# A change to a kernel

A Trainium2 kernel in raw Bass. Each change is traced through the code before it is run; then its result is given, and at the end why.

## The inputs

From the reference program:

~~~python
D_MODEL = 2048
BATCH = 1
SEQ = 256
DEPTH = 1
MLA_HEADS = 8
MLA_Q_RANK = 512
MLA_KV_RANK = 256
MLA_NOPE_DIM = 128
MLA_ROPE_DIM = 64
MLA_QK_DIM = MLA_NOPE_DIM + MLA_ROPE_DIM
MLA_V_DIM = 128
MLA_WIDTH = MLA_HEADS * MLA_V_DIM
ROPE_THETA = 10000.0
Q_BLOCK = 128
NEG_INF = -1e30
GLA_HEADS = 4
GLA_VALUE_DIM = D_MODEL // 2
GLA_KEY_DIM = GLA_VALUE_DIM // 2
GLA_HEAD_K = GLA_KEY_DIM // GLA_HEADS
GLA_HEAD_V = GLA_VALUE_DIM // GLA_HEADS
GLA_GATE_RANK = 16
GLA_GATE_TAU = 16.0
GLA_CHUNK = 64
MIX_WIDTH = MLA_WIDTH + GLA_VALUE_DIM
IN_SPLITS = (MLA_Q_RANK, MLA_KV_RANK, MLA_ROPE_DIM,
             GLA_KEY_DIM, GLA_KEY_DIM, GLA_VALUE_DIM, GLA_GATE_RANK, GLA_VALUE_DIM)
IN_COLS = sum(IN_SPLITS)
D_FF = -(-8 * D_MODEL // (3 * 256)) * 256
N_MOD = 6
RMS_EPS = 1e-6
N_MEM = 256
NSA_HEADS = 16
NSA_GROUPS = 4
NSA_HPG = NSA_HEADS // NSA_GROUPS
HEAD_DIM = 64
NSA_WIDTH = NSA_HEADS * HEAD_DIM
KV_WIDTH = NSA_GROUPS * HEAD_DIM
CMP_LEN = 32
CMP_STRIDE = 16
def setup_inputs(seed=0):
    out = dict(first_inputs(seed))
    for name, value in second_inputs(seed + 1).items():
        if name != "x":
            out[name + "_2"] = value
    return out
def setup_inputs(seed=0):
    import zlib
    import numpy as np
    out = dict(_drawn_inputs(seed))
    spreads = {}
    factors = {'g_pre_mix': 2.747,
     'g_post_mix': 4.431,
     'g_q': 8.0,
     'g_kv': 7.691,
     'g_gla': 15.135,
     'g_pre_ffn': 4.171,
     'g_post_ffn': 18.768,
     'rel_bias_2': 2.868,
     'ln_mix_pre_2': 4.563,
     'ln_mix_post_2': 4.875,
     'ln_x_pre_2': 5.249,
     'ln_x_post_2': 14.878,
     'ln_mem_2': 3.442,
     'ln_ffn_pre_2': 3.566,
     'ln_ffn_post_2': 17.056,
     'cmp_pe_2': 24.174,
     'pool_scale_2': 5.413}
    for name, (base, spread) in spreads.items():
        noise = np.random.default_rng([zlib.crc32(name.encode()), seed]).standard_normal(out[name].shape)
        drawn = base * np.exp(spread * noise) if base else spread * noise
        out[name] = __import__('jax').numpy.asarray(drawn.astype(out[name].dtype))
    for name, factor in factors.items():
        out[name] = (out[name] * factor).astype(out[name].dtype)
    return out
~~~

## The kernel

This version passes the check below. Parts that the changes do not touch are left out, as marked.

~~~python
from contextlib import ExitStack, contextmanager
import numpy as np
import concourse.bass as bass
from concourse import mybir
F32 = mybir.dt.float32
F32R = mybir.dt.float32r
I32 = mybir.dt.int32
U32 = mybir.dt.uint32
ACT = mybir.ActivationFunctionType
ALU = mybir.AluOpType
AX = mybir.AxisListType
P = 128
SEQ, D, RB = 256, 2048, 2
KT = D // P
EPS = 1e-6
NEG = -1e30
MH, QR, KVR, NOPE, ROPE, VD = 8, 512, 256, 128, 64, 128
QKD = NOPE + ROPE
HALF = ROPE // 2
GH, GK, GV, CH = 4, 128, 256, 64
# ... lines 21 to 23 left out
Z_QG = Z_KR + ROPE
Z_KG = Z_QG + GKEY
# ... lines 26 to 30 left out
NH, NG, HD = 16, 4, 64
HPG = NH // NG
KVW = NG * HD
CL, CS, CHID = 32, 16, 128
NCMP = (SEQ - CL) // CS + 1
NCMP0 = (P - CL) // CS + 1
POOLW = (2, 4, 8, 16)
PG, PGW = 4, 256
Z2_KV = NH * HD
Z2_GL = Z2_KV + 6 * KVW
Z2_U = Z2_GL + 3 * NH
Z2_M = Z2_U + PG * PGW
# ... lines 43 to 45 left out
XH, XD = 4, 128
# ... lines 47 to 52 left out
C_ID, C_TRI, C_BLK, C_ONE, C_FLIP, C_MASK, C_INVF = 0, 128, 256, 384, 512, 640, 1024
# ... lines 54 to 80 left out
class Slabs:
# ... lines 82 to 99 left out
    def lins(self, ahead=0):
        return self.plus(self.lin + ahead, self.plin)
# ... lines 102 to 106 left out
class Chain:
    def __init__(self, eng, sem):
        self.eng, self.sem, self.n = eng, sem, 0
    def __call__(self, ins):
        self.n += 1
        ins.then_inc(self.sem, 1)
# ... lines 113 to 125 left out
def build(nc, A, out):
    ctx = ExitStack()
    with ctx:
        named = {}
        def S(name):
            if name not in named:
                named[name] = ctx.enter_context(nc.semaphore(name))
            return named[name]
        base = [-(-nc.sbuf_base // 64) * 64]
        def sb(name, shape, dt=F32):
            t = nc.alloc_sbuf_tensor_at(name, shape, dt, offset=base[0])
            base[0] += -(-4 * int(np.prod(shape[1:])) // 32) * 32
            return t
# ... lines 139 to 143 left out
        X = sb("X", [P, RB, D])
# ... lines 145 to 148 left out
        xkT = sb("xkT", [P, XH, SEQ])
# ... lines 150 to 154 left out
        CON = sb("CON", [P, CONST_W])
        vT = sb("vT", [P, P])
        bT = sb("bT", [P, P])
        modA = sb("modA", [P, 4, KT])
        gT = sb("gT", [P, KT])
        cT = sb("cT", [P, KT])
        nstat = sb("nstat", [P, len(NORMS), 3, RB])
        psq = sb("psq", [P, len(POST), RB, 4])
        eps = sb("eps", [P, 1])
# ... lines 164 to 170 stand in the diff
        posf = sb("posf", [P, RB])
        assert base[0] <= nc.sbuf_usable_end, (base[0], nc.sbuf_usable_end)
        Z = at("Z", [P, RB, ZW], zb)
        Z2 = at("Z2", [P, RB, Z2W], zb)
        ROWB = at("ROWB", [P, RB, D], zb)
        MEM = at("MEM", [P, RB, D], zb + 4 * 4096)
        HROW = at("HROW", [P, RB, 512], zb + 4 * 4096)
        SIL = at("SIL", [P, RB, 512], zb + 4 * 5120)
        JUNK = at("JUNK", [P, D], zb + 4 * 8192)
        TMP = at("TMP", [P, 2, 512], zb + 4 * 10240)
        HTh = at("HTh", [P, 4, SEQ], zb + 4 * 11264, F32R)
        HTl = at("HTl", [P, 4, SEQ], zb + 4 * 12288, F32R)
        ACC = at("ACC", [P, D], zb + 4 * 13408)
# ... lines 184 to 190 left out
        PB = [ctx.enter_context(nc.psum_tensor(f"bank{b}", [P, 512], F32)) for b in range(8)]
        ident = CON[:, C_ID:C_ID + P]
# ... lines 193 to 229 left out
        REL = at("REL", [P, NH, SEQ], misc)
# ... lines 231 to 233 left out
        peT = at("peT", [2 * HD, 2, CS], misc + 4 * 4224)
        perow = at("perow", [2 * CS, 2 * HD], misc + 4 * 4288)
        hidT = at("hidT", [CHID, 2, NG * NCMP], misc + 4 * 4480)
        onehot = at("onehot", [BUCKETS, SEQ], zb + 4 * 11264)
        rb16 = at("rb16", [NH, BUCKETS], zb + 4 * 11520)
        rbT = at("rbT", [BUCKETS, NH], zb + 4 * 11552)
        relrow = sb("relrow", [NH, REL_W])
# ... lines 241 to 251 stand in the diff
        xpT = at("xpT", [P, 2, 512], xt0 + 4 * 2048)
        rel_d = nc.dram_tensor("rel_scratch", [NH, P, REL_W], F32, kind="Internal").ap()
        def kview(w, rows):
            return w.rearrange("(t p) n -> p t n", p=P)
        W = {k: kview(A[k], None) for k in (
            "w_ada", "w_in", "w_uq", "w_uk", "w_uv", "w_out", "w_ffn_gate", "w_ffn_up", "w_ffn_down", "w_in_2",
            "w_br_attn_2", "w_br_pool_2", "w_mix_out_2", "w_xq_2", "w_xkv_2", "w_xo_2", "w_gate_2", "w_up_2",
# ... lines 259 to 261 left out
        slab_done, hi_made, slab_used, chunk_out = S("slab_done"), S("hi_made"), S("slab_used"), S("chunk_out")
        landed = [S(f"slab_landed{k}") for k in range(4)]
        @block.sync
        def _(sp):
            st = Slabs()
            def slab(src, parts, linear=True):
# ... lines 268 to 276 left out
                sp.dma_start(dst, src).then_inc(landed[r % 4], 16)
                st.next(linear)
            def ada(v, k):
                slab(W["w_ada"][:, k, v * D:(v + 1) * D], (D,), False)
            def cols(w, s, c0, width):
                slab(W[w][:, 4 * s:4 * s + 4, c0:c0 + width], (4, width))
            def load(name, dst, src, **how):
                sp.dma_start(dst, src, **how).then_inc(S(name), 16)
# ... lines 285 to 292 left out
            load("vec_in", BROW[0:96, :], A["b_ada"].rearrange("(t p) -> t p", p=P))
            load("vec_in", BROW[96:112, :], A["g_post_mix"].rearrange("(t p) -> t p", p=P))
            load("vec_in", BROW[112:128, :], A["g_post_ffn"].rearrange("(t p) -> t p", p=P))
            load("pos_in", posi[:, :], A["positions"].rearrange("(r p) -> p r", p=P), allow_slow_non_contiguous=True)
# ... lines 297 to 311 stand in the diff
                    for s in range(4):
                        slab(W["w_in"][:, 4 * s:4 * s + 4, bass.ds(i * (4 * ZC) + c * ZC, ZC)], (4, ZC))
                        slab(W["w_ada"][:, 4 * c + s, bass.ds(i * D + 2 * D, D)], (D,), False)
            cols("w_uq", 0, 0, 512)
# ... lines 316 to 330 left out
            def ffn(gate, up, down):
                def part(w, j):
                    for s in range(4):
                        src = bass.ds(j * 512, 512) if st.i is not None else slice(j * 512, j * 512 + 512)
                        slab(W[w][:, 4 * s:4 * s + 4, src], (4, 512))
                def part_down(j):
                    for n in range(4):
                        src = bass.ds(j * 4, 4) if st.i is not None else slice(j * 4, j * 4 + 4)
# ... lines 339 to 365 left out
            sp.wait_ge(S("nsa_o"), 3 * NH * RB)
# ... lines 367 to 390 left out
        def _(act):
            st = Slabs()
            def f(out_, in_, func, name, **kw):
                act.activation(out_, in_, func, **kw).then_inc(S(name), 1)
            def hi(width=2048):
                act.wait_ge(landed[st.raw % 4], st.landed())
                if st.lin >= 2:
                    act.wait_ge(slab_used, st.lins(-1))
                act.activation(wh[:, st.lin % 2, 0:width], raw[:, st.raw % 4, 0:width], ACT.Copy).then_inc(hi_made, 1)
                st.next()
            def skip(n=1):
                for _ in range(n):
                    st.next(False)
# ... lines 404 to 429 left out
            def turn_hi(name, dst, k0=0, gain=None):
                for b in range(TURN_N[name]):
# ... lines 432 to 439 left out
                    if name in GAINED:
                        act.wait_ge(S("gained"), GAIN0[name] + b + 1)
                        src = TMP[:, g % 2, :]
                    else:
                        act.wait_ge(S("turned"), g + 1)
                        src = PB[4 + g % 2][:, :]
                    f(dst[:, k0 + 2 * b:k0 + 2 * b + 2, :].rearrange("p t n -> p (t n)"), src, ACT.Copy, "turn_hi")
            def chunk_evac(c, dst, width, scale=1.0, done=None, it=None):
                act.wait_ge(slab_used, done)
                for r in range(RB):
                    act.activation(dst(r), PB[2 * (c % 2) + r][:, 0:width], ACT.Copy, scale=scale).then_inc(chunk_out, 1)
            act.wait_ge(S("vec_out"), 2)
            f(cT[:, :], vT[:, V_C:V_C + 16], ACT.Silu, "c_gated")
            act.wait_ge(S("mem_in"), 16)
            act.wait_ge(S("zeroed"), 2)
# ... lines 455 to 471 stand in the diff
            norm_rows("x", lambda r: X[:, r, :], lambda r: ROWB[:, r, :])
            chunk_evac(1, lambda r: xv[:, r, :], 512, done=8)
            turn_hi("x", XTh)
            hi()
            with act.Fori(0, 2) as i, st.loop(i, 2, 32, 16):
                for c in range(4):
                    for s in range(3):
                        skip()
# ... lines 480 to 482 left out
                    act.wait_ge(slab_used, st.lins(-1))
                    for r in range(RB):
                        act.activation(Z[:, r, bass.ds(i * (4 * ZC) + c * ZC, ZC)],
                                       PB[2 * (c % 2) + r][:, 0:ZC], ACT.Copy).then_inc(chunk_out, 1)
# ... lines 487 to 516 left out
            for h in range(GH):
                act.wait_ge(S("gla_o"), h + 1)
                for r in range(RB):
                    if h + r:
                        act.wait_ge(S("gla_sq"), RB * h + r)
                    f(JUNK[:, 0:GV], PB[h][:, GV * r:GV * r + GV], ACT.Square, "gla_sq",
                      accum_out=gst[:, 0, h, r:r + 1])
# ... lines 524 to 538 left out
            for b in range(4):
                if b == 1:
                    hi()
                act.wait_ge(S("kT_made"), b + 1) if b < 3 else act.wait_ge(slab_used, st.lins(-1))
                f(kTn[b // 2][:, 2 * (b % 2):2 * (b % 2) + 2, :].rearrange("p h n -> p (h n)"),
                  PB[(4, 5, 6, 7)[b]][:, :], ACT.Copy, "kT_out")
            for c in range(2):
                act.wait_ge(S("v_made"), c + 1) if c == 0 else act.wait_ge(slab_used, st.lins())
                for r in range(RB):
                    act.activation(vrow[:, r, 512 * c:512 * c + 512], PB[2 * ((CHUNK0["uv"] + c) % 2) + r][:, :],
                                   ACT.Copy).then_inc(chunk_out, 1)
# ... lines 550 to 581 left out
            def ffn(k, pre, added, more, gain=None):
# ... lines 583 to 586 left out
                def chunk(j):
                    for _ in range(4):
                        hi()
                    act.wait_ge(slab_used, st.lins(-1))
                    if not isinstance(j, int) or k or j:
                        act.wait_ge(S("h_made"), j * RB + b0)
                    for r in range(RB):
                        act.activation(SIL[:, r, :], PB[r][:, :], ACT.Silu).then_inc(S("silu_out"), 1)
                    for _ in range(3):
                        hi()
                def hidden_hi(j):
                    for b in range(2):
                        act.wait_ge(S("h_turned"), j * 2 + (b0 + b + 1))
                        act.activation(HTh[:, 2 * b:2 * b + 2, :].rearrange("p t n -> p (t n)"), PB[4 + b][:, :],
                                       ACT.Copy).then_inc(S("hid_hi"), 1)
# ... lines 602 to 623 left out
            for c0, width in Z2_PARTS:
                with act.Fori(0, Z2N // 2) as i, st.loop(i, Z2N // 2, 8, 8):
                    for c in range(2):
# ... lines 627 to 629 left out
                        act.wait_ge(slab_used, st.lins(-1))
                        for r in range(RB):
                            act.activation(Z2[:, r, bass.ds(i * (2 * width) + (c0 + c * width), width)],
                                           PB[2 * (c % 2) + r][:, 0:width], ACT.Copy).then_inc(chunk_out, 1)
# ... lines 634 to 639 left out
            f(vc[:, :, :].rearrange("p g n -> p (g n)"), PB[7][0:NCMP, 0:NG * HD], ACT.Copy, "kc_out")
            for k in range(8):
                act.wait_ge(S("nq_turned"), k + 1)
                f(QT[:, 2 * k:2 * k + 2, :].rearrange("p h n -> p (h n)"), PB[4 + k % 4][0:HD, :], ACT.Copy, "nq_out",
                  scale=HD ** -0.5)
            for k in range(4):
                act.wait_ge(S("nk_turned"), k + 1)
# ... lines 647 to 663 stand in the diff
                    if u >= 2:
                        act.wait_ge(S("n_pv"), u - 1)
                    f(pT[:, u % 2, 0:nb * P], PB[4 + u % 2][:, 0:nb * P], ACT.Copy, "npT_out")
            for r in range(RB):
                f(Z2[:, r, Z2_M:Z2W], Z2[:, r, Z2_M:Z2W], ACT.Sigmoid, "merge_gated")
# ... lines 669 to 696 left out
            for h in range(XH + 1):
                if h < XH:
                    act.wait_ge(S("x_maxed"), h + 1)
                    for r in range(RB):
                        if h >= 2:
                            act.wait_ge(S("xp_turned"), h - 1)
                        f(xp[:, h % 2, SEQ * r:SEQ * r + SEQ], PB[h % 2][:, SEQ * r:SEQ * r + SEQ], ACT.Exp, "x_exped",
                          bias=mst[:, h % 4, 0, r:r + 1], accum_out=mst[:, h % 4, 1, r:r + 1])
# ... lines 705 to 719 left out
        def _(pe):
# ... lines 721 to 734 left out
            def slab_mm(banks, kts, width, first, last, lhs=None):
                hi_t, lo_t = lhs or (XTh, XTl)
                pe.wait_ge(slab_done, st.raws(1))
                n = len(kts)
                w = [t[:, st.lin % 2, 0:n * width].rearrange("p (t n) -> p t n", t=n) for t in (wh, wl)]
                for r in range(RB):
                    for q, k in enumerate(kts):
                        rows = slice(P * r, P * r + P)
                        out_ = PB[banks[r]][:, 0:width]
                        pe.matmul(out_, hi_t[:, k, rows], w[0][:, q, :], start=first and q == 0, stop=False)
                        pe.matmul(out_, hi_t[:, k, rows], w[1][:, q, :], start=False, stop=False)
                        mm = pe.matmul(out_, lo_t[:, k, rows], w[0][:, q, :], start=False, stop=last and q == n - 1)
                mm.then_inc(slab_used, 1)
                st.next()
            def chunk(c, kts, width, skip=0, free=None):
                if free is not None:
                    pe.wait_ge(chunk_out, free)
                elif c >= 2:
                    pe.wait_ge(chunk_out, RB * (c - 1))
                n = len(kts) // 4
                for s in range(n):
                    slab_mm((2 * (c % 2), 2 * (c % 2) + 1), kts[4 * s:4 * s + 4], width, s == 0, s == n - 1)
                    for _ in range(skip):
                        st.next(False)
            ALL = list(range(KT))
            def mod_sum(v):
                pe.wait_ge(slab_done, st.raws())
                if v:
                    pe.wait_ge(S("mod_ready"), v)
# ... lines 764 to 778 left out
            pe.transpose(PB[0][:, 0:126], VROW[0:126, :], ident[0:126, 0:126]).then_inc(S("vec_turned"), 1)
            pe.transpose(PB[1][:, 0:P], BROW[:, :], ident).then_inc(S("vec_turned"), 1)
            pe.wait_ge(S("rel_bias_in"), 32)
            pe.transpose(PB[2][0:BUCKETS, 0:NH], rb16[:, :], ident[0:NH, 0:NH]).then_inc(S("rel_turned"), 1)
            pe.wait_ge(S("rel_turned_out"), 1)
            pe.matmul(PB[3][0:NH, 0:SEQ], rbT[:, :], onehot[:, :], start=True, stop=True).then_inc(S("rel_made"), 1)
# ... lines 785 to 794 stand in the diff
                    for r in range(RB):
                        h = 2 * b + k
                        mm = pe.transpose(PB[6 + b][:, SEQ * k + P * r:SEQ * k + P * r + P], HROW[:, r, XD * h:XD * h + XD],
                                          ident)
# ... lines 799 to 806 stand in the diff
            turned_ready("x")
            with pe.Fori(0, 2) as i, st.loop(i, 2, 32, 16):
                for c in range(4):
                    chunk(c, ALL, ZC, skip=1, free=i * 8 + (RB * (c + 1) if c else RB))
                pe.wait_ge(slab_done, st.raws())
                pe.wait_ge(S("mod_ready"), i + 2)
                for k in range(KT):
# ... lines 814 to 839 left out
            for b in range(4):
                c0 = (Z_QG, Z_KG)[b % 2]
# ... lines 842 to 858 left out
            for m in range(3 * GH):
                h, n = m // 3, m % 3
                rows = slice(CH * (n % 2), CH * (n % 2) + CH)
                bank, half = (6 + h // 2, h % 2) if n == 1 else (h, n // 2)
# ... lines 863 to 889 left out
            for b in range(4):
                for k in range(2):
                    h = 2 * b + k
                    o = PB[4 + b][:, SEQ * k:SEQ * k + SEQ]
                    for t in range(2):
                        cols = slice(NOPE * h, NOPE * h + NOPE)
# ... lines 896 to 902 left out
            for c in range(2):
                n = CHUNK0["uv"] + c
                pe.wait_ge(chunk_out, RB * (n - 1))
                for r in range(RB):
                    o, rows = PB[2 * (n % 2) + r][:, :], slice(P * r, P * r + P)
                    for t in range(2):
                        cols = slice(512 * c, 512 * c + 512)
# ... lines 910 to 921 left out
            for t in range(MH + 3):
# ... lines 923 to 931 left out
                if 0 <= h < MH:
# ... lines 933 to 935 left out
                    for r in range(RB):
                        nk = P * (r + 1)
# ... lines 938 to 1012 left out
            pe.wait_ge(S("mod_ready"), 6)
# ... lines 1014 to 1023 left out
            pe.transpose(PB[6][:, 0:2 * CS], perow[:, :], ident[0:2 * CS, 0:2 * CS]).then_inc(S("pe_turned"), 1)
            for b in range(4):
                for k in range(2):
                    for r in range(RB):
                        c0 = Z2_KV + KVW * (b // 2) + HD * (2 * (b % 2) + k)
                        cols = slice(SEQ * k + P * r, SEQ * k + P * r + P)
# ... lines 1030 to 1040 left out
            pe.matmul(PB[6][0:HD, 0:NG * NCMP], w2s[:, 0, :], hidT[:, 0, :], start=True, stop=True).then_inc(S("kc_done"), 1)
# ... lines 1042 to 1046 left out
            for k in range(8):
                if k >= 4:
                    pe.wait_ge(S("nq_out"), k - 3)
                for q in range(2):
                    for r in range(RB):
                        h = 2 * k + q
                        mm = pe.transpose(PB[4 + k % 4][0:HD, SEQ * q + P * r:SEQ * q + P * r + P],
                                          Z2[:, r, HD * h:HD * h + HD], ident)
                mm.then_inc(S("nq_turned"), 1)
            for g in range(NG):
                for b in range(2):
                    for r in range(RB):
                        c0 = Z2_KV + KVW * (2 + 2 * b) + HD * g
                        mm = pe.transpose(PB[g][0:HD, SEQ * b + P * r:SEQ * b + P * r + P], Z2[:, r, c0:c0 + HD], ident)
# ... lines 1061 to 1068 stand in the diff
                    pe.wait_ge(S("n_exped"), 3 * (u + 1))
# ... lines 1070 to 1078 stand in the diff
                    h, r = u // 2, u % 2
                    g, nk, n_c = h // HPG, P * (r + 1), (NCMP0, NCMP)[r]
                    if u >= 2:
                        pe.wait_ge(S("n_added"), u - 1)
                    q = QT[:, h, P * r:P * r + P]
                    for b in range(2):
                        pe.matmul(PB[u % 2][:, nk * b:nk * b + nk], q, KT2[:, g, b, 0:nk], start=True, stop=True)
                    if u >= 2:
# ... lines 1087 to 1093 stand in the diff
                    pe.wait_ge(S("npT_out"), u + 1)
                    pe.wait_ge(S("n_cT"), u + 1)
                    if u >= 2:
                        pe.wait_ge(S("nsa_o"), 3 * (u - 1))
                    for b in range(2):
                        for k in range(r + 1):
                            c0 = Z2_KV + KVW * (3 + 2 * b) + HD * g
# ... lines 1101 to 1106 left out
            pe.wait_ge(S("nsa_o"), 3 * NH * RB)
            for m in range(2 * PG):
                g, t = m // 2, m % 2
                c0 = Z2_U + PGW * g + P * t
# ... lines 1111 to 1116 left out
            for g in range(PG):
                pe.wait_ge(S("pool_lo"), g + 1)
                for q in range(2):
                    o, cols = PB[4 + g][:, SEQ * q:SEQ * q + SEQ], slice(P * q, P * q + P)
                    for t in range(2):
                        pe.matmul(o, w[0][:, g, t, cols], XTh[:, 2 * g + t, :], start=t == 0, stop=False)
                        pe.matmul(o, w[0][:, g, t, cols], XTl[:, 2 * g + t, :], start=False, stop=False)
                        mm = pe.matmul(o, w[1][:, g, t, cols], XTh[:, 2 * g + t, :], start=False, stop=t == 1)
                mm.then_inc(S("pool_lin") if g < PG - 1 else slab_used, 1)
            st.next()
            pe.wait_ge(S("pool_lo"), 2 * PG)
# ... lines 1128 to 1139 stand in the diff
                chunk(CHUNK0["mix"] + c, ALL, 512)
            turn("xq", lambda r, k: ROWB[:, r, P * k:P * k + P], lambda: pe.wait_ge(S("normed"), RB * 7))
            turned_ready("xq")
            chunk(CHUNK0["xq"], ALL, 512)
            pe.wait_ge(chunk_out, RB * CHUNK0["xo"])
# ... lines 1145 to 1185 left out
        def _(dve):
            st = Slabs()
            link = Chain(dve, S("dve_step"))
            def tt(out_, a, b, op):
                return dve.tensor_tensor(out_, a, b, op)
            def lo(width=2048):
                dve.wait_ge(hi_made, st.lins(1))
                tt(wl[:, st.lin % 2, 0:width], raw[:, st.raw % 4, 0:width], f32(wh[:, st.lin % 2, 0:width]),
                   ALU.subtract).then_inc(slab_done, 1)
                st.next()
            def ada(k):
                dve.wait_ge(landed[st.raw % 4], st.landed())
                if st.raw or st.i is not None:
                    dve.wait_ge(slab_done, st.raws())
                w = raw[:, st.raw % 4, :]
                if k == 0:
                    ins = dve.tensor_scalar(ACC[:, :], w, cT[:, 0:1], None, ALU.mult)
                else:
                    ins = dve.scalar_tensor_tensor(ACC[:, :], w, cT[:, k:k + 1], ACC[:, :], ALU.mult, ALU.add)
                ins.then_inc(slab_done, 1)
                st.next(False)
            def mod_fin(v):
                dve.wait_ge(S("mod_sum"), v + 1)
                if v in (0, 3):
                    tt(modA[:, (0, 0, 0, 2)[v], :], PB[7][:, 0:KT], bT[:, KT * v:KT * v + KT], ALU.add)\
                        .then_inc(S("mod_ready"), 1)
                elif v in (1, 4):
                    gain = vT[:, V_PRE_MIX:V_PRE_MIX + KT] if v == 1 else vT[:, V_PRE_FFN:V_PRE_FFN + KT]
                    link(tt(mtmp[:, :], PB[7][:, 0:KT], bT[:, KT * v:KT * v + KT], ALU.add))
                    dve.scalar_tensor_tensor(modA[:, 1 if v == 1 else 3, :], mtmp[:, :], 1.0, gain, ALU.add, ALU.mult)\
                        .then_inc(S("mod_ready"), 1)
                else:
                    gain = bT[:, 96:112] if v == 2 else bT[:, 112:128]
                    link(tt(mtmp[:, :], PB[7][:, 0:KT], bT[:, KT * v:KT * v + KT], ALU.add))
                    tt(gT[:, :], mtmp[:, :], gain, ALU.mult).then_inc(S("mod_ready"), 1)
            def norm_inv(name):
                j = NORMS.index(name)
                dve.wait_ge(S("rooted"), j + 1)
                dve.reciprocal(nstat[:, j, 2, :], nstat[:, j, 1, :]).then_inc(S("rooted_inv"), 1)
            def turn_lo(name, hi_t, lo_t, gain=None, shift=None, k0=0):
                n = TURN_N[name]
                def gained(b):
                    g = TURN0[name] + b
                    dve.wait_ge(S("turned"), g + 1)
                    for k in range(2):
                        kt = 2 * b + k
                        half = slice(SEQ * k, SEQ * k + SEQ)
                        ins = dve.tensor_scalar(TMP[:, g % 2, half], PB[4 + g % 2][:, half], gain[:, kt:kt + 1],
                                                shift[:, kt:kt + 1], ALU.mult, ALU.add)
                    ins.then_inc(S("gained"), 1)
                def rest(b):
                    g = TURN0[name] + b
                    dve.wait_ge(S("turn_hi"), HI0[name] + b + 1)
                    src = TMP[:, g % 2, :] if shift is not None else PB[4 + g % 2][:, :]
# ... lines 1240 to 1242 left out
                def gained_rest(b):
                    g = TURN0[name] + b
                    dve.wait_ge(S("turn_hi"), HI0[name] + 2 * b + 2)
                    for k in range(2):
                        kt = 2 * b + k
                        ins = dve.scalar_tensor_tensor(lo_t[:, k0 + kt, :], PB[4 + g % 2][:, SEQ * k:SEQ * k + SEQ],
                                                       gain[:, kt:kt + 1], f32(hi_t[:, k0 + kt, :]), ALU.mult, ALU.subtract)
                    ins.then_inc(S("turn_free"), 1)
# ... lines 1251 to 1259 left out
            def norm_row2(name):
# ... lines 1261 to 1263 left out
                src = MEM if name == "mem" else X
                dve.tensor_scalar(ROWB[:, 1, :], src[:, 1, :], nstat[:, j, 2, 1:2], None, ALU.mult).then_inc(S("normed"), 1)
            def weigh(name, c):
                m = 4 * RB * POST.index(name) + RB * c
                for r in range(RB):
                    dve.wait_ge(S("part_sq"), m + r + 1)
                    y = ROWB[:, r, 512 * c:512 * c + 512]
                    tt(y, y, G[:, 512 * c:512 * c + 512], ALU.mult).then_inc(S("weighed"), 1)
            def add_normed(name):
                j, q = NORMS.index(name), POST.index(name)
                dve.wait_ge(S("part_sq"), 4 * RB * (q + 1))
                dve.tensor_reduce(nstat[:, j, 0, :], psq[:, q, :, :], AX.X, ALU.add).then_inc(S("squared"), RB)
# ... lines 1276 to 1279 left out
                for r in range(RB):
                    dve.scalar_tensor_tensor(X[:, r, :], ROWB[:, r, :], nstat[:, j, 2, r:r + 1], X[:, r, :], ALU.mult,
                                             ALU.add).then_inc(S("x_added"), 1)
# ... lines 1283 to 1287 left out
                dve.tensor_copy((vT, bT)[k][:, 0:n], PB[k][:, 0:n]).then_inc(S("vec_out"), 1)
            dve.wait_ge(S("rel_turned"), 1)
            dve.tensor_copy(rbT[:, :], PB[2][0:BUCKETS, 0:NH]).then_inc(S("rel_turned_out"), 1)
            dve.wait_ge(S("rel_made"), 1)
# ... lines 1292 to 1314 stand in the diff
            mod_fin(1)
            dve.wait_ge(S("mod_ready"), 2)
            turn_lo("x", XTh, XTl, gain=modA[:, 1, :], shift=modA[:, 0, :])
            lo(4 * ZC)
            with dve.Fori(0, 2) as i, st.loop(i, 2, 32, 16):
# ... lines 1320 to 1328 left out
                dve.tensor_copy(msum[:, bass.ds(i * KT, KT)], PB[7][:, 0:KT]).then_inc(S("mod_ready"), 1)
            dve.wait_ge(S("mod_ready"), 4)
            link(tt(mtmp[:, :], msum[:, 0:KT], bT[:, 2 * KT:3 * KT], ALU.add))
            tt(gT[:, :], mtmp[:, :], bT[:, 96:112], ALU.mult).then_inc(S("gate_ready"), 1)
            tt(modA[:, 2, :], msum[:, KT:2 * KT], bT[:, 3 * KT:4 * KT], ALU.add).then_inc(S("gate_ready"), 1)
# ... lines 1334 to 1337 left out
            for r in range(RB):
                for k in range(2):
# ... lines 1340 to 1345 left out
                    for q, part in enumerate(TWO_PI_PARTS):
                        src, dst = ((a, m), (m, a), (a, m))[q]
# ... lines 1348 to 1352 left out
            for r in range(RB):
                dve.wait_ge(S("log1p"), r + 1)
                link(dve.scalar_tensor_tensor(la[:, r, :], PB[r][:, :], 0.0, kd[:, r, :], ALU.min, ALU.subtract))
                dve.tensor_scalar(la[:, r, :], la[:, r, :], 1.0 / 16.0, None, ALU.mult).then_inc(S("log_a"), 1)
            dve.wait_ge(S("cum"), 2 * RB)
            dve.wait_ge(S("einv_out"), RB)
            for r in range(RB):
                tt(bcs[:, r, :], PB[6 + r][:, :], bcs[:, r, :], ALU.subtract).then_inc(S("left"), 1)
            for r in range(RB):
                q, k = Z[:, r, Z_QG:Z_KG], Z[:, r, Z_KG:Z_VG]
                dve.scalar_tensor_tensor(q, q, GK ** -0.5, eb[:, r, :], ALU.mult, ALU.mult).then_inc(S("decayed"), 1)
                dve.wait_ge(S("edec_out"), r + 1)
                tt(kd[:, r, :], k, kd[:, r, :], ALU.mult).then_inc(S("k_decayed"), 1)
                dve.wait_ge(S("k_decayed"), r + 1)
                tt(k, k, einv[:, r, :], ALU.mult).then_inc(S("decayed"), 1)
            link(dve.memset(attT[:, :, :, :], 0.0))
            for b in range(2):
                dve.wait_ge(S("gla_scored"), b + 1)
                for k in range(2):
                    for r in range(RB):
                        ins = dve.copy_predicated(attT[:, 2 * b + k, r, :], tri.bitcast(U32),
                                                  PB[4 + b][:, SEQ * k + P * r:SEQ * k + P * r + P])
                ins.then_inc(S("att_masked"), 1)
            for m in range(3 * GH):
                h, n = m // 3, m % 3
                dve.wait_ge(S("state_add"), 6 * (h // 2) + 6)
                bank, half = (6 + h // 2, h % 2) if n == 1 else (h, n // 2)
                src = PB[bank][:, GV * half:GV * half + GV]
                if n == 0:
                    dve.tensor_copy(states[:, h, 0, :], src).then_inc(S("stated"), 1)
                else:
                    dve.wait_ge(S("stated"), m)
                    dve.scalar_tensor_tensor(states[:, h, n, :], states[:, h, n - 1, :], decay[:, h, n:n + 1], src,
                                             ALU.mult, ALU.add).then_inc(S("stated"), 1)
# ... lines 1387 to 1450 left out
            def ffn(k, pre, gain, shift, more):
# ... lines 1452 to 1458 left out
                def hidden(j):
                    for r in range(RB):
# ... lines 1461 to 1463 left out
                        tt(HROW[:, r, :], SIL[:, r, :], PB[2 + r][:, :], ALU.mult).then_inc(S("h_made"), 1)
# ... lines 1465 to 1470 left out
                def add(n, j, used):
                    dve.wait_ge(slab_used, used)
                    dve.wait_ge(S("y_added"), j * 8 + (y0 + 2 * n + RB))
                    banks = ((6, 7), (0, 1), (6, 7), (2, 3))[n]
                    for r in range(RB):
                        y = ROWB[:, r, 512 * n:512 * n + 512]
                        tt(y, y, PB[banks[r]][:, :], ALU.add).then_inc(S("y_added"), 1)
                for _ in range(7):
                    lo()
                dve.wait_ge(slab_used, st.lins())
# ... lines 1481 to 1483 left out
                with dve.Fori(0, FN - 1) as i, st.loop(i, FN - 1, 12, 12):
                    for _ in range(8):
                        lo()
                    dve.wait_ge(slab_used, st.lins(-1))
# ... lines 1488 to 1517 left out
            dve.tensor_copy(peT[:, :, :].rearrange("p k l -> p (k l)"), PB[6][:, 0:2 * CS]).then_inc(S("pe_out"), 1)
            dve.wait_ge(S("pe_out"), 1)
            for b in range(4):
                dve.wait_ge(S("raw_turned"), b + 1)
                k, g, n = b // 2, 2 * (b % 2), SEQ // CS
                def tokens(ap):
                    return ap.rearrange("p (m l) -> p m l", l=CS)
                tt(tokens(rawT[0:HD, k, g:g + 2, :].rearrange("p g n -> p (g n)")), tokens(PB[b][0:HD, :]),
                   peT[0:HD, k:k + 1, :].broadcast_to([HD, 2 * n, CS]), ALU.add)
                for q in range(2):
                    ins = tt(tokens(rawT[HD:2 * HD, k, g + q, 0:SEQ - CS]), tokens(PB[b][HD:2 * HD, SEQ * q + CS:SEQ * q + SEQ]),
                             peT[HD:2 * HD, k:k + 1, :].broadcast_to([HD, n - 1, CS]), ALU.add)
# ... lines 1530 to 1537 stand in the diff
                    if u >= 2:
                        dve.wait_ge(S("n_pv"), u - 1)
                    dve.tensor_copy(pcT[0:n_c, b, :], PB[2 + b][0:n_c, P:2 * P]).then_inc(S("n_cT"), 1)
                u = t
                if u < NH * RB:
# ... lines 1543 to 1580 stand in the diff
            for g in range(PG):
                dve.wait_ge(S("pool_hi"), g + 1)
                sl = (slice(None), slice(2 * g, 2 * g + 2), slice(None))
                tt(XTl[sl].rearrange("p t n -> p (t n)"), PB[g][:, :], f32(XTh[sl].rearrange("p t n -> p (t n)")),
                   ALU.subtract).then_inc(S("pool_lo"), 1)
            lo()
            for g in range(PG):
                dve.wait_ge(S("pool_lin"), g + 1) if g < PG - 1 else dve.wait_ge(slab_used, st.lins(-1))
                for q in range(2):
                    k = V_PS + 2 * g + q
                    ins = dve.tensor_scalar(TMPP[:, g % 2, SEQ * q:SEQ * q + SEQ], PB[4 + g][:, SEQ * q:SEQ * q + SEQ],
                                            vT[:, k:k + 1], None, ALU.mult)
                ins.then_inc(S("pool_scaled"), 1)
                dve.wait_ge(S("pool_hi"), PG + g + 1)
                sl = (slice(None), slice(8 + 2 * g, 10 + 2 * g), slice(None))
                tt(XTl[sl].rearrange("p t n -> p (t n)"), TMPP[:, g % 2, :], f32(XTh[sl].rearrange("p t n -> p (t n)")),
# ... lines 1597 to 1613 stand in the diff
                    lo()
                    if c and s == 1:
                        dve.wait_ge(S("gain_in"), 16)
                        weigh("mix", c - 1)
            add_normed("mix")
            norm_row2("xq")
            turn_lo("xq", XTh, XTl, gain=vT[:, V_LN_X:V_LN_X + KT])
            for _ in range(4):
                lo()
            for t in range(XH + 2):
# ... lines 1624 to 1631 left out
                if 0 <= h < XH:
                    dve.wait_ge(S("x_pv"), h + 1)
                    link(dve.reciprocal(mst[:, h % 4, 2, :], mst[:, h % 4, 1, :]))
                    for r in range(RB):
                        dve.tensor_scalar(SIL[:, r, XD * h:XD * h + XD], PB[2 + h % 2][:, P * r:P * r + XD],
                                          mst[:, h % 4, 2, r:r + 1], None, ALU.mult).then_inc(S("xatt_o"), 1)
# ... lines 1638 to 1656 left out
    host.update(const=const, band=band, onehot=onehot)
# ... lines 1658 to 1663 left out
~~~

## The check

Each version is built for the chip and then run in the instruction-level simulator with its race detector on. The run must end, and the outputs must be finite and agree with the reference within bounds. A version can fail by a data race, a semaphore race, a deadlock, NaN or inf, wrong values, a read of memory that it has not written, or a refusal by the build. The simulator fills memory that was never written with NaN and refuses most reads of bytes that still belong to an earlier tile.

## Change 1, to the kernel above

~~~diff
--- before.py
+++ after.py
@@ -164,7 +164,7 @@
         one = sb("one", [P, 1])
         mtmp = sb("mtmp", [P, KT])
         msum = sb("msum", [P, 2 * KT])
-        nwt = sb("nwt", [P, 4, 3])
+        nwt = sb("nwt", [P, 8, 3])
         ang = sb("ang", [P, RB, 2, HALF])
         cs = sb("cs", [P, RB, 2, HALF])
         posi = sb("posi", [P, RB], I32)
@@ -241,11 +241,13 @@
         kcT = sb("kcT", [HD, NG, NCMP])
         vc = sb("vc", [NCMP, NG, HD])
         pcT = sb("pcT", [NCMP, 2, P])
-        pc = sb("pc", [P, 2, 16])
-        nst = sb("nst", [P, 4, 3, 3])
+        pc = sb("pc", [P, 4, 16])
+        nst = sb("nst", [P, 8, 3, 3])
+        nprob = sb("nprob", [P, 2, 512])
         band = at("band", [P, PG, 3 * P], misc)
         assert base[0] <= nc.sbuf_usable_end, (base[0], nc.sbuf_usable_end)
-        NSPROB = lambda k: Z2[:, k, Z2_KV:Z2_KV + 512]
+        def NSPROB(k):
+            return Z2[:, k, Z2_KV:Z2_KV + 512] if k < 2 else nprob[:, k - 2, :]
         xqT = at("xqT", [P, XH, SEQ], xt0)
         TMPP = at("TMPP", [P, 2, 512], misc + 4 * 1536)
         xp = at("xp", [P, 2, 512], xt0 + 4 * 1024)
@@ -297,15 +299,14 @@
             load("rel_bias_in", rb16[:, :], A["rel_bias_2"])
             load("rel_bias_in", onehot[:, :], A["onehot"])
             load("x_in", X[:, :, :], A["x"].rearrange("(r p) n -> p r n", p=P))
-            for k in range(KT):
+            for k in range(4):
                 ada(0, k)
-            for s in range(4):
-                cols("w_xkv_2", s, 0, 512)
-            for s in range(4):
-                cols("w_xkv_2", s, 512, 512)
-                ada(1, 2 * s)
-                ada(1, 2 * s + 1)
-            for k in range(8, KT):
+            for c in range(2):
+                for s in range(4):
+                    cols("w_xkv_2", s, 512 * c, 512)
+                    for k in range(3):
+                        ada(c, 3 * s + k + (4 if c == 0 else 0))
+            for k in range(12, KT):
                 ada(1, k)
             with sp.Fori(0, 2) as i, st.loop(i, 2, 32, 16):
                 for c in range(4):
@@ -455,17 +456,19 @@
             norm_stats("mem", lambda r: MEM[:, r, :], D)
             norm_rows("mem", lambda r: MEM[:, r, :], lambda r: ROWB[:, r, :])
             turn_hi("mem", XTh, gain=vT[:, V_LN_MEM:V_LN_MEM + KT])
-            skip(16)
-            for s in range(5):
+            skip(4)
+            hi()
+            for s in range(4):
+                skip(3)
                 hi()
             chunk_evac(0, lambda r: HROW[:, r, :], 512, done=4)
             for b in range(2):
                 act.wait_ge(S("xk_turned"), b + 1)
                 f(xkT[:, 2 * b:2 * b + 2, :].rearrange("p h n -> p (h n)"), PB[6 + b][:, :], ACT.Copy, "xk_out")
             for s in range(3):
-                skip(2)
+                skip(3)
                 hi()
-            skip(10)
+            skip(7)
             act.wait_ge(S("x_in"), 16)
             norm_stats("x", lambda r: X[:, r, :], D)
             act.wait_ge(S("turned"), TURN0["x"])
@@ -647,17 +650,17 @@
                 f(KT2[:, k, :, :].rearrange("p b n -> p (b n)"), PB[k][0:HD, :], ACT.Copy, "nk_out")
             for r in range(RB):
                 f(Z2[:, r, Z2_GL:Z2_U], Z2[:, r, Z2_GL:Z2_U], ACT.Sigmoid, "gates_out")
-            for t in range(NH * RB + 2):
+            for t in range(NH * RB + 3):
                 u = t - 1
                 if 0 <= u < NH * RB:
                     nk, nc_ = (P, NCMP0) if u % 2 == 0 else (SEQ, NCMP)
                     act.wait_ge(S("n_maxed"), u + 1)
                     for b in range(2):
-                        f(NSPROB(u % 2)[:, b * nk:b * nk + nk], NSPROB(u % 2)[:, b * nk:b * nk + nk], ACT.Exp, "n_exped",
-                          bias=nst[:, u % 4, 0, b:b + 1], accum_out=nst[:, u % 4, 1, b + 1:b + 2])
-                    f(pc[:, u % 2, 0:nc_], pc[:, u % 2, 0:nc_], ACT.Exp, "n_exped",
-                      bias=nst[:, u % 4, 0, 2:3], accum_out=nst[:, u % 4, 1, 0:1])
-                u = t - 2
+                        f(NSPROB(u % 4)[:, b * nk:b * nk + nk], NSPROB(u % 4)[:, b * nk:b * nk + nk], ACT.Exp, "n_exped",
+                          bias=nst[:, u % 8, 0, b:b + 1], accum_out=nst[:, u % 8, 1, b + 1:b + 2])
+                    f(pc[:, u % 4, 0:nc_], pc[:, u % 4, 0:nc_], ACT.Exp, "n_exped",
+                      bias=nst[:, u % 8, 0, 2:3], accum_out=nst[:, u % 8, 1, 0:1])
+                u = t - 3
                 if 0 <= u < NH * RB:
                     nb = 2 + 2 * (u % 2)
                     act.wait_ge(S("n_turned"), u + 1)
@@ -785,10 +788,10 @@
             turn("mem", lambda r, k: ROWB[:, r, P * k:P * k + P], lambda: pe.wait_ge(S("normed"), RB))
             turned_ready("mem")
             pe.wait_ge(S("vec_out"), 2)
-            for _ in range(KT):
+            for _ in range(4):
                 st.next(False)
+            chunk(0, ALL, 512, skip=3)
             mod_sum(0)
-            chunk(0, ALL, 512)
             pe.wait_ge(chunk_out, RB)
             for b in range(2):
                 for k in range(2):
@@ -799,8 +802,8 @@
                 mm.then_inc(S("xk_turned"), 1)
             pe.wait_ge(S("xk_out"), 2)
             pe.wait_ge(S("rel_row"), 1)
-            chunk(1, ALL, 512, skip=2)
-            for _ in range(8):
+            chunk(1, ALL, 512, skip=3)
+            for _ in range(4):
                 st.next(False)
             mod_sum(1)
             turn("x", lambda r, k: ROWB[:, r, P * k:P * k + P], lambda: pe.wait_ge(S("normed"), RB * 2))
@@ -1061,8 +1064,8 @@
                 mm.then_inc(S("nk_turned"), 1)
             pe.wait_ge(S("nq_out"), 8)
             pe.wait_ge(S("nk_out"), 4)
-            for t in range(NH * RB + 3):
-                u = t - 2
+            for t in range(NH * RB + 4):
+                u = t - 3
                 if 0 <= u < NH * RB:
                     r = u % 2
                     nk, n_c = P * (r + 1), (NCMP0, NCMP)[r]
@@ -1070,9 +1073,9 @@
                     if u >= 2:
                         pe.wait_ge(S("npT_out"), u - 1)
                     pe.wait_ge(S("n_added"), u + 1)
-                    pe.transpose(PB[2 + u % 2][0:n_c, P:2 * P], pc[:, u % 2, 0:n_c], ident)
+                    pe.transpose(PB[2 + u % 2][0:n_c, P:2 * P], pc[:, u % 4, 0:n_c], ident)
                     for b in range(2 * (r + 1)):
-                        mm = pe.transpose(PB[4 + u % 2][:, P * b:P * b + P], NSPROB(u % 2)[:, P * b:P * b + P], ident)
+                        mm = pe.transpose(PB[4 + u % 2][:, P * b:P * b + P], NSPROB(u % 4)[:, P * b:P * b + P], ident)
                     mm.then_inc(S("n_turned"), 1)
                 u = t
                 if u < NH * RB:
@@ -1087,7 +1090,7 @@
                         pe.wait_ge(S("n_cT"), u - 1)
                     pe.matmul(PB[2 + u % 2][:, 0:n_c], q, kcT[:, g, 0:n_c], start=True, stop=True)\
                         .then_inc(S("n_scored"), 1)
-                u = t - 3
+                u = t - 4
                 if 0 <= u < NH * RB:
                     h, r = u // 2, u % 2
                     g, n_c = h // HPG, (NCMP0, NCMP)[r]
@@ -1128,12 +1131,12 @@
             turn("att", lambda r, k: Z2[:, r, P * k:P * k + P], lambda: None)
             turned_ready("att")
             for c in range(4):
-                if c:
-                    pe.wait_ge(S("merged"), 3 * RB * c)
+                if c >= 2:
+                    pe.wait_ge(S("merged"), 3 * RB * (c - 1))
                 for half in range(2):
                     for s in range(2):
                         k = 8 * half + 4 * s
-                        slab_mm((2 * half, 2 * half + 1), ALL[k:k + 4], 512, s == 0, s == 1)
+                        slab_mm((4 * (c % 2) + 2 * half, 4 * (c % 2) + 2 * half + 1), ALL[k:k + 4], 512, s == 0, s == 1)
             turn("y", lambda r, k: Z2[:, r, P * k:P * k + P], lambda: pe.wait_ge(S("merged"), 3 * RB * 4))
             turned_ready("y")
             for c in range(4):
@@ -1292,23 +1295,19 @@
             dve.tensor_copy(relrow[:, 0:SEQ], PB[3][0:NH, 0:SEQ]).then_inc(S("rel_row"), 1)
             dve.memset(relrow[:, SEQ:REL_W], NEG).then_inc(S("rel_row"), 1)
             dve.wait_ge(S("c_gated"), 1)
-            for k in range(8):
+            for k in range(4):
                 ada(k)
             norm_row2("mem")
-            for k in range(8, KT):
-                ada(k)
             turn_lo("mem", XTh, XTl, gain=vT[:, V_LN_MEM:V_LN_MEM + KT])
-            lo()
-            lo()
-            mod_fin(0)
-            dve.wait_ge(S("mod_ready"), 1)
-            for s in range(2):
-                lo()
-            for s in range(4):
-                lo()
-                ada(2 * s)
-                ada(2 * s + 1)
-            for k in range(8, KT):
+            for c in range(2):
+                for s in range(4):
+                    lo()
+                    for k in range(3):
+                        ada(3 * s + k + (4 if c == 0 else 0))
+                if c == 0:
+                    mod_fin(0)
+                    dve.wait_ge(S("mod_ready"), 1)
+            for k in range(12, KT):
                 ada(k)
             dve.wait_ge(S("turned"), TURN0["x"])
             norm_row2("x")
@@ -1530,8 +1529,8 @@
                 ins.then_inc(S("raw_out"), 1)
             dve.wait_ge(S("gates_out"), RB)
             dve.wait_ge(S("rel_in"), 16)
-            for t in range(NH * RB + 3):
-                u = t - 2
+            for t in range(NH * RB + 4):
+                u = t - 3
                 if 0 <= u < NH * RB:
                     b, n_c = u % 2, (NCMP0, NCMP)[u % 2]
                     dve.wait_ge(S("n_turned"), u + 1)
@@ -1543,38 +1542,38 @@
                     h, r = u // 2, u % 2
                     nk, n_c = P * (r + 1), (NCMP0, NCMP)[r]
                     dve.wait_ge(S("n_scored"), u + 1)
-                    if u >= 2:
-                        dve.wait_ge(S("n_turned"), u - 1)
+                    if u >= 4:
+                        dve.wait_ge(S("n_turned"), u - 3)
                     b = u % 2
                     off = P if r == 0 else 0
-                    s3 = NSPROB(b)[:, 0:2 * nk].rearrange("p (c n) -> p c n", c=2)
+                    s3 = NSPROB(u % 4)[:, 0:2 * nk].rearrange("p (c n) -> p c n", c=2)
                     for c in range(2):
                         tt(s3[:, c, :], PB[b][:, nk * c:nk * c + nk], REL[:, h, off:off + nk], ALU.add)
                     c0 = (P - 1 + CL if r == 0 else CL - 1)
-                    tt(pc[:, b, 0:n_c], PB[2 + b][:, 0:n_c], REL[:, h, c0:c0 + CS * (n_c - 1) + 1:CS], ALU.add)\
+                    tt(pc[:, u % 4, 0:n_c], PB[2 + b][:, 0:n_c], REL[:, h, c0:c0 + CS * (n_c - 1) + 1:CS], ALU.add)\
                         .then_inc(S("n_added"), 1)
                     dve.wait_ge(S("n_added"), u + 1)
-                    dve.tensor_reduce(nst[:, u % 4, 2, 0:2], s3, AX.X, ALU.max)
-                    link(dve.tensor_reduce(nst[:, u % 4, 2, 2:3], pc[:, b, 0:n_c], AX.X, ALU.max))
-                    dve.tensor_scalar(nst[:, u % 4, 0, :], nst[:, u % 4, 2, :], -1e29, -1.0, ALU.max, ALU.mult)\
+                    dve.tensor_reduce(nst[:, u % 8, 2, 0:2], s3, AX.X, ALU.max)
+                    link(dve.tensor_reduce(nst[:, u % 8, 2, 2:3], pc[:, u % 4, 0:n_c], AX.X, ALU.max))
+                    dve.tensor_scalar(nst[:, u % 8, 0, :], nst[:, u % 8, 2, :], -1e29, -1.0, ALU.max, ALU.mult)\
                         .then_inc(S("n_maxed"), 1)
-                u = t - 3
+                u = t - 4
                 if 0 <= u < NH * RB:
                     h, r, b = u // 2, u % 2, u % 2
-                    link(dve.tensor_scalar(nst[:, u % 4, 1, :], nst[:, u % 4, 1, :], 1.0, None, ALU.max))
-                    link(dve.reciprocal(nst[:, u % 4, 1, :], nst[:, u % 4, 1, :]))
+                    link(dve.tensor_scalar(nst[:, u % 8, 1, :], nst[:, u % 8, 1, :], 1.0, None, ALU.max))
+                    link(dve.reciprocal(nst[:, u % 8, 1, :], nst[:, u % 8, 1, :]))
                     gl = Z2[:, r, Z2_GL + 3 * h:Z2_GL + 3 * h + 3]
-                    wt = nwt[:, u % 4, :]
-                    link(tt(wt, nst[:, u % 4, 1, :], gl, ALU.mult))
+                    wt = nwt[:, u % 8, :]
+                    link(tt(wt, nst[:, u % 8, 1, :], gl, ALU.mult))
                     dve.wait_ge(S("n_pv"), u + 1)
                     o = Z2[:, r, HD * h:HD * h + HD]
                     po = PB[6 + b]
                     for c, q in enumerate((1, 2, 0)):
                         src = po[:, HD * c:HD * c + HD]
                         if c == 0:
-                            ins = dve.tensor_scalar(o, src, nwt[:, u % 4, q:q + 1], None, ALU.mult)
+                            ins = dve.tensor_scalar(o, src, nwt[:, u % 8, q:q + 1], None, ALU.mult)
                         else:
-                            ins = dve.scalar_tensor_tensor(o, src, nwt[:, u % 4, q:q + 1], o, ALU.mult, ALU.add)
+                            ins = dve.scalar_tensor_tensor(o, src, nwt[:, u % 8, q:q + 1], o, ALU.mult, ALU.add)
                         ins.then_inc(S("nsa_o"), 1)
                         if c < 2:
                             dve.wait_ge(S("nsa_o"), 3 * u + c + 1)
@@ -1597,17 +1596,22 @@
                    ALU.subtract).then_inc(S("pool_lo"), 1)
             turn_lo("att", XTh, XTl)
             dve.wait_ge(S("merge_gated"), RB)
+            before = st.lin - 1
+            def merge(c):
+                dve.wait_ge(slab_used, before + 4 * (c + 1))
+                cols = slice(512 * c, 512 * c + 512)
+                for r in range(RB):
+                    ga, gp = (Z2[:, r, Z2_M + D * k + 512 * c:Z2_M + D * k + 512 * c + 512] for k in range(2))
+                    tt(ga, ga, PB[4 * (c % 2) + r][:, :], ALU.mult).then_inc(S("merged"), 1)
+                    tt(gp, gp, PB[4 * (c % 2) + 2 + r][:, :], ALU.mult).then_inc(S("merged"), 1)
+                    dve.wait_ge(S("merged"), 6 * c + 3 * r + 2)
+                    tt(Z2[:, r, cols], ga, gp, ALU.add).then_inc(S("merged"), 1)
             for c in range(4):
                 for s in range(4):
                     lo()
-                dve.wait_ge(slab_used, st.lins(-1))
-                cols = slice(512 * c, 512 * c + 512)
-                for r in range(RB):
-                    ga, gp = (Z2[:, r, Z2_M + D * k + 512 * c:Z2_M + D * k + 512 * c + 512] for k in range(2))
-                    tt(ga, ga, PB[r][:, :], ALU.mult).then_inc(S("merged"), 1)
-                    tt(gp, gp, PB[2 + r][:, :], ALU.mult).then_inc(S("merged"), 1)
-                    dve.wait_ge(S("merged"), 6 * c + 3 * r + 2)
-                    tt(Z2[:, r, cols], ga, gp, ALU.add).then_inc(S("merged"), 1)
+                    if c and s == 1:
+                        merge(c - 1)
+            merge(3)
             turn_lo("y", XTh, XTl)
             for c in range(4):
                 for s in range(4):
~~~

### Trace

1. Hunks in order.
 - `nwt` goes from 4 to 8 slots, `pc` from 2 to 4, `nst` from 4 to 8. `nprob` [P,2,512] is new, and `NSPROB(k)` uses Z2 for k<2 and `nprob` above.
 - SP: the slab order changes for `ada(0)`, `w_xkv_2` and `ada(1)`.
 - ACT: matching skips and `hi()`; the NSA loop has one more stage, with slots u%4 and u%8.
 - PE: `chunk(0)` and `chunk(1)` take skip=3; the NSA transposes move to t-3 and PV to t-4; the mix matmuls alternate banks 0-3 and 4-7.
 - DVE: `lo`/`ada` order, NSA stages, and `merge(c)` delayed into the next chunk.

2. Slab order, counted by hand.
 - SP: 4 `ada(0)`; then for c=0, four of [lin, 3 ada] with ada(0, 3s+k+4), covering 4..15; for c=1, four of [lin, 3 ada(1)] covering 0..11; then ada(1) 12..15. Total is 4+16+16+4=40.
 - Before: 16 + 4 + 4*3 + 8 = 40, the same total, with 8 linear. Later raw indices are unchanged.
 - DVE: ada(0..3), then per c four of [lo, 3 ada], then ada(12..15). Same order, same k values.
 - PE: 4 skips, then `chunk(0, skip=3)` is 16, `chunk(1, skip=3)` is 16, then 4. Total 40.

3. ACT slabs.
 - `skip(4)`, `hi()` (lin 0), then four of `skip(3); hi()`: positions 4, 8, 12, 16, 20. That is lin 0..4, lin 4 being the first slab of c=1.
 - After the evacuations, three of `skip(3); hi()`: 24, 28, 32 (lin 5..7). Then `skip(7)`: 33..39. The next position is 40.
 - The later `hi()` before the x loop finds position 40, the first `w_in` slab. Consistent.

4. Does the early ordering deadlock?
 - ACT `hi` for lin>=2 waits `slab_used >= lins(-1)`, that is, PE used lin-2. For lin 4 that is lin 2 used.
 - PE's `chunk(0)` for slab s waits `slab_done >= raws(1)`, which needs DVE to have done that slab's `lo`. DVE's `lo` waits `hi_made`. DVE's ada needs only landings and its previous `slab_done`.
 - PE reaches `chunk(0)` after `turned_ready("mem")`, which needs DVE's `turn_lo("mem")`. DVE now runs it after 4 adas and `norm_row2`. `norm_row2("mem")` needs ACT's statistics, and ACT's mem work comes before its skips. No cycle.
 - The ring has 4 raw slots; SP's guard is left out. With four adas first, DVE frees the slots without PE, so SP proceeds.
 - The wl slot lin%2 is overwritten by `lo` for lin 2 only after `hi_made` 3, which itself waited for lin 0 used.

5. mod_sum(0) placement and ACC. Is ACC overwritten by ada(1, 0) before PE sums ada(0)?
 - PE: `chunk(0)` then `mod_sum(0)`, which waits `slab_done >= st.raws()`. After chunk(0) st is at 20, so it waits for all 20.
 - DVE: after c=0, `mod_fin(0)` waits `mod_sum >= 1`, then `mod_ready` 1. Then c=1's adas start, with k=0 overwriting ACC after the sum.
 - PE's `mod_sum(0)` comes after chunk 0, needing `slab_done` 20, reached by DVE's loop before `mod_fin(0)`. No cycle. Does ACT lag? ACT `hi` of lin 3 needs lin 1 used, which PE reaches with lo 1 done. Closed by `dve.wait_ge(S("mod_sum"), v + 1)`.
 - After that PE waits `chunk_out >= RB`: ACT waits `slab_used` done=4 after its `hi` lin 4, which needs lin 2 used and slab 20 landed. SP issuing slab 20 into slot 0 needs slab 16 consumed (done by `lo` of lin 3's raw slab 16). Fine.

6. Does PE's bank 7 for the mod sum meet other users?
 - `mod_fin` reads `PB[7][:, 0:KT]`. The xk transposes write PB[6+b], b=1 being bank 7. PE now runs `mod_sum(0)` after chunk 0 and then the transposes, so DVE's `mod_fin(0)` read of bank 7 must come before PE's transpose into bank 7.
 - Before the change, the order was `mod_sum(0)`, `chunk(0)`, then `wait chunk_out RB`, transposes. What ordered DVE's read earlier? DVE did `lo, lo, mod_fin(0), wait mod_ready, lo, lo`, and chunk 0's slabs 2 and 3 waited on those `lo`s through `slab_done`. So the read preceded `slab_used` 4, which preceded `chunk_out` RB, which preceded the transposes.
 - Now: chunk 0's `slab_used` 4 is before the mod sum. PE then waits only `chunk_out, RB`. ACT's chunk_evac(0) waits `slab_used` 4, preceded by `hi()` of lin 4. That `hi` waits `landed` of slab 20 and `slab_used >= lins(-1)`; at lin 4 this is 3. No wait there names DVE's `mod_ready`.
 - Is there an indirect edge? Slab 20's landing follows SP's ring wait for slab 16 to be consumed, whose consumption is `slab_done` 17. That precedes ada 17..19 and `mod_fin(0)`. So the landing does not follow `mod_fin(0)`.
 - The evacuation of chunk 0 then releases PE; its next instruction in the printed code is the transpose loop, of which lines 796 to 801 are partly shown: `mm = pe.transpose(PB[6 + b][...], HROW...)`. The line between `for b in range(2): for k in range(2):` and `for r in range(RB):` is printed and holds no wait.

7. Correction check on step 6: what could order DVE's read before b=1's write?
 - PE after `mod_sum(0)`: `pe.wait_ge(chunk_out, RB)`, then b=0 transposes into bank 6, then b=1 into bank 7. There is no `mod_ready` wait: `mod_sum(v)` waits `mod_ready` only `if v`.
 - DVE: `dve.wait_ge(S("mod_sum"), v + 1)` then the tensor_tensor reading `PB[7][:, 0:KT]`, incrementing `mod_ready` to 1. PE first waits on `mod_ready` in `mod_sum(1)`, after the transposes and chunk 1.
 - `mod_sum`'s matmuls presumably target bank 7, since `mod_fin` reads them there; the body is left out in lines 764 to 778, but the reader's bank is printed.
 - Columns overlap: b=1, k=0, r=0 writes columns 0..127 of bank 7, the read covers 0..15. This is both a write after read and a same-bank access of two engines, which the Trainium skill's PSUM page says the hardware does not arbitrate and must be semaphore-guarded by bank and quadrant.
 - `chunk_out` RB is met by ACT, whose program before it waits on `slab_used` 3 and 4, `landed` and `turned`; none follows DVE's `mod_fin(0)`. So nothing orders the two.

8. NSA pipeline, remaining places.
 - u's scores go to slot u%4 at t=u; exp at t=u+1; transposes at t=u+3; PV at t=u+4. Slot reuse: scores of u=4 wait `n_turned >= u-3 = 1`, so u=0's transposes are complete. `pc` is transposed before `mm` of the same u, and the increment is on the last transpose; matmuls complete in order. Closed.
 - DVE at t=4 handles u=1's pcT copy (t-3), u=4's scores, then u=0's output. It waits `n_turned` 2; PE at t=4 transposes u=1 after `n_exped` 6. Fine.
 - Banks: scores in PB[u%2] and PB[2+u%2][:, 0:n_c]. PE at t=2 scores u=2 over bank 0 and waits `n_added` 1 and `n_cT >= u-1` under `if u >= 2`. For u=2, n_cT>=1 means u=0's pcT copied, which happens at t=3 in DVE, after PE's transposes of u=0 at t=3. PE at t=2 waits `n_cT` 1 before reaching t=3.

9. Is that a deadlock? The line before `pe.matmul(PB[2 + u % 2][:, 0:n_c]...` is `pe.wait_ge(S("n_cT"), u - 1)`, guarded by `if u >= 2`, in the u=t block.
 - At t=2, u=2: wait `n_cT >= 1`. `n_cT` is incremented only by DVE's copy of u=0, following `dve.wait_ge(S("n_turned"), 1)`. `n_turned` is incremented by PE's transposes at `u = t - 3 = 0`, at t=3, later in PE's queue than the wait at t=2.
 - PE waits in program order, so it never reaches t=3. Before the change, the transposes were at u=t-2, hence at t=2 ahead of the scores, and the wait was met.
 - DVE at t=2 waits `n_scored` 3, and at t=3 `n_turned` 1; ACT waits `n_maxed` 3. All stop for ever.
 - The line is unchanged context, and no hunk moves the transposes back.

10. Merge: `merge(c-1)` reads banks 4*(c%2).. after `slab_used` before+4c; PE writes chunk c>=2 after `merged` 6(c-1). DVE's `lo` for s=0,1 of chunk c runs first, and ACT's `hi` needs only earlier slabs used. Closes.

11. Weighing. The wait on `n_cT` in PE's t=2 trip is certain on every schedule to stop the run. The unordered bank 7 accesses come earlier in the run: PE's b=1 transposes are released by ACT's evacuation while DVE still must finish `mod_fin(0)`. Timing makes the overlap only possible, since DVE's small read follows `mod_sum` soon, though a detector that goes by ordering may report it first. The deadlock is certain and is ranked first; the bank 7 race is the alternative.

Verdict before the run: it deadlocks (chance of passing: 3 in 100).

### Result

The version failed with a data race.

~~~text
PsumBankConflict: PSUM bank conflict (core 0): DVE READ(bank7) and the earlier PE WRITE(bank7) both use PSUM bank 7, partitions 0-31, and nothing orders them: the earlier instruction is PE instruction #156 and engine DVE is only synchronized with PE instructions through #148.
Prior Instruction I-3043 :  PE Matmult out=[dt.float32@bank7_set+384:[[512, 128], [1, 128]]] in=[dt.float32@CON_59_set:[[1056, 128], [1, 128]], dt.float32@HROW_80_set+896:[[1024, 128], [1, 128]]] start_tensor_calc=True stop_tensor_calc=True is_transpose=True tile_size=(128, 128) tile_position=(0, 0)  update:S[xk_turned]++1
Current Instruction I-8708 : DVE TensorTensor wait:S[mod_sum]>=1 out=[dt.float32@modA_62_set:[[64, 128], [1, 16]]] in=[dt.float32@bank7_set:[[512, 128], [1, 16]], dt.float32@bT_61_set:[[128, 128], [1, 16]]] op=AluOpType.add  update:S[mod_ready]++1
~~~

## Trying a fix

Step 7 found it: PE #156, the last transpose on `xk_turned`, is unordered with `mod_fin(0)`'s bank 7 read; #148 is DVE's horizon. PE needs `mod_ready` 1. Step 9's `n_cT` deadlock needs u-3; banks 2/3 now need `n_added` u+3 before transposing.

~~~diff
--- before.py
+++ after.py
@@ -793,4 +793,5 @@
             chunk(0, ALL, 512, skip=3)
             mod_sum(0)
+            pe.wait_ge(S("mod_ready"), 1)
             pe.wait_ge(chunk_out, RB)
             for b in range(2):
@@ -1073,5 +1074,5 @@
                     if u >= 2:
                         pe.wait_ge(S("npT_out"), u - 1)
-                    pe.wait_ge(S("n_added"), u + 1)
+                    pe.wait_ge(S("n_added"), min(u + 3, NH * RB))
                     pe.transpose(PB[2 + u % 2][0:n_c, P:2 * P], pc[:, u % 4, 0:n_c], ident)
                     for b in range(2 * (r + 1)):
@@ -1087,6 +1088,6 @@
                     for b in range(2):
                         pe.matmul(PB[u % 2][:, nk * b:nk * b + nk], q, KT2[:, g, b, 0:nk], start=True, stop=True)
-                    if u >= 2:
-                        pe.wait_ge(S("n_cT"), u - 1)
+                    if u >= 4:
+                        pe.wait_ge(S("n_cT"), u - 3)
                     pe.matmul(PB[2 + u % 2][:, 0:n_c], q, kcT[:, g, 0:n_c], start=True, stop=True)\
                         .then_inc(S("n_scored"), 1)
~~~

DVE reaches `mod_ready` 1 without the xk transposes, so that wait closes. In trip t PE transposes t-3 after add t-1 has read the same bank 2 or 3, and score t follows the copy of t-4. DVE supplies both in trip t-1, and `min` caps the tail at 32, so no cycle appears. The merge counts also agree. Left-out lines and a further hidden fault remain the risk. Chance of passing: 86 in 100.

The patched version passed the check.

The run confirms that no reported fault remains; the patched version was not run on a chip. It cures the race and keeps the deeper pipeline. The `mod_ready` wait gives up overlap of the xk transposes with `mod_fin(0)`. The `n_added` wait stands before the `NSPROB` transposes too, though only the `pc` transpose shares the add's bank. No run tested the two attention hunks alone, so neither is proven separately.

## Why change 1 failed

The rule, in the Trainium skill's PSUM page, is that two engines on one bank and quadrant must be ordered. The page says the hardware does not arbitrate, so overlap on a chip raises an error and can corrupt data (not run).

The old order protected bank 7: `mod_fin(0)` and its `mod_ready` wait preceded two `lo()` calls whose `slab_done` the end of chunk 0 needed.

The attention loop held a second fault, a wait in PE's queue for work that only a later PE instruction releases: `n_cT` 1 before the first transposes. The same-bank rule then asks for the `n_added` wait: with transposes at t-3, the score of t-1 already lies in the bank that the `pc` transpose writes, and DVE must have read it first.

The trace in hindsight. Steps 6 and 7 reached the real pair; step 11 ranked it wrongly. It said "Timing makes the overlap only possible" and put the deadlock first. The order is missing on every schedule, and an order-based detector meets it long before the attention loop.

Step 9's deadlock does stand in the failing code, but no run reached it. In the patched version the wait at t=4 needs the copy of u=0, whose transposes PE issued at t=3. Step 9's "at t=3 `n_turned` 1" is not reached either: DVE stops at t=2 on `n_scored` 3.

Step 8's "Fine" at t=4 speaks of a trip that the failing code cannot reach either, and its bank check missed that the `pc` transpose of u meets the add of u+2. Step 6 called the transpose lines "partly shown"; the diff and the listing together print them all, and no line stands between `for k in range(2):` and `for r in range(RB):`. Step 10 misnamed the banks: `merge(c - 1)` reads from bank 4*((c-1)%2) up, not from 4*(c%2), which is where PE writes chunk c; the waits it quotes are as printed.

To carry over. When a PSUM sum is moved behind the work that used to carry its reader's ordering, look for a semaphore chain from that read to the bank's next writer. When a check goes by ordering and two faults are certain in the code, rank an unordered pair that executes early above a hang that executes later.
